# A change to a kernel

A Trainium2 kernel in raw Bass. Each change is traced through the code before it is run; then its result is given, and at the end why.

## The inputs

From the reference program:

~~~python
D_MODEL = 1024
BATCH = 1
SEQ = 256
DEPTH = 2
GRID_W = 64
CTX_LEN = 256
HEAD_DIM = 64
ROPE_BASE = 10000.0
NORM_EPS = 1e-6
NEG_INF = -1e30
Q_BLOCK = 128
DIFF_HEADS = 4
DIFF_WIDTH = DIFF_HEADS * 2 * HEAD_DIM
NA_HEADS = 8
NA_WIDTH = NA_HEADS * HEAD_DIM
NA_MAX_ROWS = 8
NA_COLS = 16
AB_Q_COLS = DIFF_WIDTH + NA_WIDTH
AB_IN = 3 * DIFF_WIDTH + 3 * NA_WIDTH
AB_OUT = DIFF_WIDTH + NA_WIDTH
GQA_HEADS = 16
GQA_KV_HEADS = 4
GQA_GROUP = GQA_HEADS // GQA_KV_HEADS
SWA_WINDOW = 128
C_Q_COLS = GQA_HEADS * HEAD_DIM
C_KV_COLS = GQA_KV_HEADS * HEAD_DIM
C_IN = C_Q_COLS + 2 * C_KV_COLS
FFN_HIDDEN = (8 * D_MODEL + 3 * 256 - 1) // (3 * 256) * 256
N_EVEN = (DEPTH + 1) // 2
N_ODD = DEPTH // 2
DEPTH_2 = 4
N_MIXERS = 3
MEM_LEN = 256
BLOCK = 128
ROPE_THETA = 10000.0
NEG = -1e30
LN_EPS = 1e-5
RMS_EPS = 1e-6
A_HEADS = 16
A_KV_HEADS = 4
A_HEAD_DIM = 64
A_WINDOW = 128
LRU_WIDTH = D_MODEL
LRU_BLOCKS = 4
LRU_BLOCK_W = LRU_WIDTH // LRU_BLOCKS
LRU_CONV = 4
LRU_C = 8.0
def setup_inputs(seed=0):
    out = dict(first_inputs(seed))
    for name, value in second_inputs(seed + 1).items():
        if name != "x":
            out[name + "_2"] = value
    return out
def setup_inputs(seed=0):
    import zlib
    import numpy as np
    out = dict(_drawn_inputs(seed))
    spreads = {}
    factors = {'norm_g': 8.0,
     'diff_lambda': 8.0,
     'diff_sub_g': 8.0,
     'na_rpb': 8.0,
     'attn_sinks': 8.0,
     'final_g': 5.481,
     'a_sinks_2': 7.629,
     'b_conv_b_2': 8.0,
     'b_b_rgate_2': 38.513,
     'b_b_igate_2': 8.0,
     'c_q_norm_2': 8.0,
     'c_kv_norm_2': 8.0,
     'f_conv_b_2': 8.0}
    for name, (base, spread) in spreads.items():
        noise = np.random.default_rng([zlib.crc32(name.encode()), seed]).standard_normal(out[name].shape)
        drawn = base * np.exp(spread * noise) if base else spread * noise
        out[name] = jnp.asarray(drawn.astype(out[name].dtype))
    for name, factor in factors.items():
        out[name] = (out[name] * factor).astype(out[name].dtype)
    return out
~~~

## The kernel

This version passes the check below. Parts that the changes do not touch are left out, as marked.

~~~python
import math
from contextlib import ExitStack
import numpy as np
import concourse.bass as bass
from concourse import mybir
P = 128
T = 256
D = 1024
KD = D // P
UNIT = 1024
# ... lines 11 to 16 stand in the diff
LOOPS = (FT - 2) // BODY - 1
PEELED = range(2 + BODY * LOOPS, FT)
N_COND = P + 4 * (KD - 1)
EPS_RMS = 1e-6
# ... lines 21 to 46 left out
    at, n = {}, 0
    for name, size in sizes:
        at[name] = n
        n += size
    return at, n
CONSTS = {"cos_ax": 0, "sin_ax": 256, "cos": 512, "sin": 768, "swap": 1024, "ident": 1152,
          "swa": 1280, "causal": 1536, "band1": 2048, "na": 2560}
N_CONSTS = 2560 + 384
def constants():
# ... lines 56 to 59 left out
    half = np.concatenate([inv[:, None] * row, inv[:, None] * col])
# ... lines 61 to 67 left out
    swap = np.zeros((P, P), np.float32)
# ... lines 69 to 91 left out
    at, n = {}, 0
    for name, size in stages:
        at[name] = n
        n += size
    return at, n
UNITS, N_UNITS = unit_bases()
COLS, N_COLS = column_layout()
class Ledger:
    def __init__(self):
        self.at = {}
# ... lines 102 to 105 left out
    def mark(self, semaphore, *event):
        name = self.name_of[id(semaphore)]
        self.count[name] += 1
        self.at[event] = (name, self.count[name])
        return semaphore, 1
    def when(self, *event):
        if event not in self.at:
            if self.final:
                raise KeyError(event)
            return next(iter(self.semaphores.values())), 1
        name, value = self.at[event]
        return self.semaphores[name], value
def write_program(nc, ins, out, ledger):
# ... lines 119 to 123 left out
    mark, when = ledger.mark, ledger.when
    with ExitStack() as ctx:
        def sb(name, cols, dt=fp32):
            return ctx.enter_context(nc.sbuf_tensor(name, [P, cols], dt))
        xt = sb("xt", 8 * 2 * T)
# ... lines 129 to 133 left out
        nbias = sb("nbias", 8 * 384)
        scr = sb("scr", 5120)
        ring_at = nc.sbuf_base
        ring = sb("ring", RING * UNIT)
        ring_low = nc.alloc_sbuf_tensor_at("ring_low", [P, RING * UNIT], fp32r, offset=ring_at)
        ring_high = sb("ring_high", RING * UNIT, fp32r)
        hid_high = sb("hid_high", 2 * T, fp32r)
        hid_low = sb("hid_low", 2 * T, fp32r)
        cols = sb("cols", N_COLS)
        consts = sb("consts", N_CONSTS)
        mods = sb("mods", 2 * 96)
        gains = sb("gains", 2 * 2 * 2 * KD)
        cond = sb("cond_silu", 2 * KD)
        cond4 = sb("cond4", N_COND, fp32r)
        ada_rows = sb("ada_rows", 512)
        ada_cols = sb("ada_cols", 16)
        small = sb("small", 96)
        soft = sb("soft", 112)
        neg_sinks = sb("neg_sinks", 48)
        ones = sb("ones", P)
        mean_of = sb("mean_of", P)
        rstd = sb("rstd", 2 * T)
        var = sb("var", 2 * T)
        sums = qt[:, 0:2 * T]
        banks = [ctx.enter_context(nc.psum_tensor(f"bank{b}", [P, 512], fp32)) for b in range(8)]
        semaphores = {}
        def sem(name):
# ... lines 161 to 166 stand in the diff
        columns_loaded = sem("columns_loaded")
        consts_loaded = sem("consts_loaded")
        x_loaded = sem("x_loaded")
        bias_loaded = sem("bias_loaded")
        mem_loaded = sem("mem_loaded")
        proj_ready = sem("proj_ready")
        stats_ready = sem("stats_ready")
        rot_ready = sem("rot_ready")
        scores_ready = sem("scores_ready")
        probs_t_ready = sem("probs_t_ready")
        attn_ready = sem("attn_ready")
        out_t_ready = sem("out_t_ready")
        gu_ready = sem("gu_ready")
        y_ready = sem("y_ready")
        act_done = sem("act_done")
        dve_done = sem("dve_done")
        dve_step = sem("dve_step")
        conv_base = sem("conv_base")
        conv_step = sem("conv_step")
        tanh_ready = sem("tanh_ready")
        glu_half = sem("glu_half")
        hid_value = sem("hid_value")
        hid_rounded = sem("hid_rounded")
        hid_ready = sem("hid_ready")
        stored = sem("stored")
        ledger.begin(semaphores)
# ... lines 193 to 208 left out
        def V(tile, c0, c1, width=D):
# ... lines 210 to 212 left out
        def const(name, n, at=0):
            return consts[:, CONSTS[name] + at:CONSTS[name] + at + n]
        def sq(k):
            return scr[:, T * k:T * (k + 1)]
        def sq2(k):
            return scr[:, 2 * T * k:2 * T * (k + 1)]
# ... lines 219 to 226 left out
        def whole(buffer, u):
            return buffer[:, UNIT * (u % RING):UNIT * (u % RING + 1)]
# ... lines 229 to 250 left out
        HALF_RB, HALF_IB = 8, 16
        LRU_C, LRU_NC = 24, 32
        NR, NB, SM, RC, ES, SS, SR = 0, 16, 32, 48, 64, 80, 96
# ... lines 254 to 257 left out
        def item(heads, nk, tiles, stream, dv, diff=None):
# ... lines 259 to 348 left out
        def one(base, s, a, i):
# ... lines 350 to 384 left out
            return FT * FFNS.index(name)
        def conv_index(name):
            return FFNS.index(name) - 3
# ... lines 388 to 406 stand in the diff
                sp.wait_ge(stored, 16 * KD)
            @block.tensor
            def _(pe):
                reader = {}
                state = {"owed": 0}
                def claim(b):
                    if b in reader:
                        pe.wait_ge(*when(*reader.pop(b)))
                def wait_unit(u):
                    pe.wait_ge(unit_ready, u + 1)
                def release(mm):
                    if state["owed"]:
                        mm.then_inc(unit_used, 1)
# ... lines 420 to 424 left out
                def wait_high(u):
                    pe.wait_ge(unit_high, u + 1)
# ... lines 427 to 432 left out
                def project(st, u0, n_tiles, src, n, depth=KD, ready=None, base=0, per_unit=1, after=None):
                    width = P * per_unit
                    opened = 0
                    if ready and per_unit == 1:
                        opened = min(3, n_tiles)
                        for k in range(depth):
                            pe.wait_ge(*when(*ready(k)))
                            for m in range(opened):
# ... lines 441 to 443 left out
                                one, mm = product(banks[m][:, 0:n], unit(u0 + m, k * width, P), src(k), k == 0,
# ... lines 445 to 474 left out
                def project_v(st, u0, n_groups, src, tok_tiles, depth=KD, width=T, units=2):
                    n = 0
                    per = depth // units
                    for j in range(n_groups):
# ... lines 479 to 481 left out
                        for t in range(tok_tiles):
                            b = n % 4
                            claim(b)
                            for k in range(depth):
                                one, mm = product(banks[b][:, 0:width], src(k, t),
                                                  unit(u + k // per, (k % per) * width, width), k == 0, k == depth - 1)
                                release(one)
                            mm.then_inc(*mark(proj_ready, st, "v", n))
                            reader[b] = (st, "vout", n)
                            n += 1
# ... lines 492 to 520 stand in the diff
                    pe.wait_ge(*when(st, "out", m))
                    pe.matmul(banks[b][:, 0:T], const("swap", P), turned(slot + m), start=True, stop=True
                              ).then_inc(*mark(rot_ready, st, "rot", m))
                    reader[b] = (st, "rope", m)
                def stats(st, tiles=KD):
                    for k in range(tiles):
                        if k == 0:
                            claim(7)
                        pe.wait_ge(*when(st, "sq", k))
                        mm = pe.matmul(banks[7][:, T:2 * T], ones[:, :], sq(k), start=(k == 0),
                                       stop=(k == tiles - 1), skip_group_check=True)
                    mm.then_inc(*mark(stats_ready, st, "stats"))
# ... lines 533 to 538 left out
                def spread(st):
                    for name, b, at in (("mean", 7, 0), ("scale", 6, 6)):
# ... lines 541 to 545 left out
                        mm.then_inc(*mark(stats_ready, st, name + "_row"))
# ... lines 547 to 578 left out
                def stats_both(st, part=range(KD)):
                    for k in part:
                        if k == 0:
                            claim(7)
                        pe.wait_ge(*when(st, "sq", k))
                        mm = pe.matmul(banks[7][:, :], ones[:, :], sq2(k), start=(k == 0), stop=(k == KD - 1))
                    if k == KD - 1:
                        mm.then_inc(*mark(stats_ready, st, "stats"))
                        reader[7] = (st, "statsread")
                def stats_summed(st, n=T):
                    squares = banks[7][:, 2 * T - n:2 * T]
                    last = KD - 1
                    def after(m):
# ... lines 592 to 595 left out
                        pe.matmul(squares, ones[:, :], sums[:, 2 * T - n:2 * T], start=True, stop=False,
                                  skip_group_check=True)
                        pe.wait_ge(*when(st, "sq", last))
                        pe.matmul(squares, ones[:, :], (sq if n == T else sq2)(last), start=False, stop=True,
                                  skip_group_check=True).then_inc(*mark(stats_ready, st, "stats"))
# ... lines 601 to 678 left out
                                                  o_sb(s, width * i + P * o, P), const("ident", P))
# ... lines 680 to 714 left out
                def ffn(name, src, ready):
                    u0, base = UNITS[name], ffn_base(name)
# ... lines 717 to 723 left out
                    def gate_up(r, t, halves=(0, 1)):
                        if t >= 2:
                            pe.wait_ge(hid_ready, r * BODY + (base + t - 1))
                        for half in halves:
# ... lines 728 to 730 left out
                            for k in range(KD):
                                one = product_high(out, unit(u, k * P, P), src(k), k == 0)
# ... lines 733 to 738 left out
                    def down(r, t, first=False, last=False):
# ... lines 740 to 742 left out
                        for mo in range(KD):
                            one, mm = product(banks[mo // 2][:, T * (mo % 2):T * (mo % 2) + T], unit(u, P * mo, P),
# ... lines 745 to 750 left out
                    for k in range(KD):
                        pe.wait_ge(*when(*ready(k)))
                        for m in range(3):
                            if k == 0:
                                wait_unit(u0 + m)
                            one, mm = product(banks[4 + m // 2][:, T * (m % 2):T * (m % 2) + T], unit(u0 + m, k * P, P),
                                              src(k), k == 0 and m != 1, k == KD - 1, skip_group_check=True)
                            if (k == 0 and m == 0) or (k == KD - 1 and m):
                                one.then_inc(unit_used, 1)
# ... lines 760 to 770 left out
                        gate_up(0, t)
                        if t < FT - 2:
                            down(0, t - 1)
# ... lines 774 to 788 stand in the diff
                project("ab", UNITS["ab"], 16, split(0, 2 * T), 2 * T, ready=lambda k: ("n01", "h", k), after=turn_ab)
                project_v("ab", UNITS["ab"] + 16, 4, tokens(0, 2 * T), 4)
                ab_needs = [("ab", "rope", m) for m in ROT0] + [("ab", "out", 15), ("ab", "vout", 15)]
# ... lines 792 to 819 left out
                for l in range(LAYERS2):
# ... lines 821 to 834 left out
                    elif kind == 1:
# ... lines 836 to 838 left out
                        for n in range(16):
# ... lines 840 to 845 left out
                            for k in range(2):
                                if g == 0:
                                    pe.wait_ge(*when(st, "usplit", 2 * (m // 2) + k))
                                one, mm = product(banks[b][:, 0:T],
# ... lines 850 to 858 left out
                    else:
# ... lines 860 to 871 left out
                        for n in range(4):
# ... lines 873 to 875 left out
                            for k in range(2):
                                one, mm = product(banks[n][:, :], tokens(0)(4 + k, t), unit(u, 512 * k, 512),
# ... lines 878 to 893 left out
                            ready=lambda k, l=l: (f"x{l}t", "o", k // 2),
                            after=stats_tokens(f"ln{l}1", xin))
                    ffn(f"f{l}", split(0), lambda k, l=l: (f"ln{l}1", "x", k))
# ... lines 897 to 904 stand in the diff
                        v = fed[0]
                        act.wait_ge(loaded[v % RING], 16 * (v // RING + 1))
                        act.activation(whole(ring_high, v), whole(ring, v), ACT.Copy).then_inc(unit_high, 1)
                        fed[0] += 1
                def evacuate(st, tiles, dst, u0, per_unit=1, scale=1.0):
                    for m in tiles:
# ... lines 911 to 913 left out
                        act.activation(d, banks[m % 4][:, 0:d.shape[1]], ACT.Copy, scale=scale
                                       ).then_inc(*mark(act_done, st, "out", m))
                def context_half(st, tiles, dst, u0, scale=1.0):
                    for m in tiles:
                        feed(u0 + m)
                        act.wait_ge(*when(st, "proj", m))
                        act.activation(dst(m)[:, T:2 * T], banks[m % 4][:, T:2 * T], ACT.Copy, scale=scale
                                       ).then_inc(*mark(act_done, st, "half", m))
# ... lines 922 to 924 left out
                def high_of(st, event, src, s=0, tiles=KD, at=0):
                    for k in range(tiles):
                        act.wait_ge(*when(st, event, k))
                        act.activation(hi(at + k, s), src(k), ACT.Copy).then_inc(*mark(act_done, st, "high", k))
                def gelu(st, tiles, u0):
                    for i, m in enumerate(tiles):
                        feed(u0 + i)
# ... lines 932 to 946 stand in the diff
                        if u0 is not None:
                            feed(u0 + k)
                        act.wait_ge(*when(st, "z", k))
                        act.activation(sq(k), src(k), ACT.Square).then_inc(*mark(act_done, st, "sq", k))
                def root(st, n=T):
                    act.wait_ge(*when(st, "var"))
                    act.activation(rstd[:, 0:n], var[:, 0:n], ACT.Sqrt).then_inc(*mark(act_done, st, "root"))
                def squares_ffn(st):
                    for k in range(KD):
                        act.wait_ge(*when(st, "z", k))
                        if k == KD // 2:
                            act.activation(banks[4][:, 0:T], X(k, 0), ACT.Copy).then_inc(*mark(act_done, st, "zheld"))
                        act.activation(banks[5][:, 0:T] if k == KD // 2 else sq(k), X(k, 0), ACT.Square
                                       ).then_inc(*mark(act_done, st, "sq", k))
                def token_root(st):
# ... lines 962 to 969 stand in the diff
                            act.wait_ge(*when(st + "1", "z", k))
                        act.activation(sq2(k), X2(k), ACT.Square).then_inc(*mark(act_done, st, "sq", k))
                def shifted(st, l, part, s, tiles=range(KD)):
                    for k in tiles:
                        act.wait_ge(*when(st, "t", k))
                        act.activation(hi(k, s), tmp(k), ACT.Identity, bias=mod(l, part, k, s)
                                       ).then_inc(*mark(act_done, st, "high", k))
                def shifted_both(st, l, part):
                    for k in range(KD):
                        for s in range(2):
                            act.wait_ge(*when(f"{st}{s}", "t", k))
                            act.activation(hi(k, s), tmp(k, s), ACT.Identity, bias=mod(l, part, k, s)
                                           ).then_inc(*mark(act_done, f"{st}{s}", "high", k))
                def affine(st, i):
                    for k in range(KD):
                        bias = col("ln_b", KD * i + k)
                        act.wait_ge(*when(st, "t", k))
                        act.activation(hi(k, 0), tmp(k), ACT.Identity, bias=bias
                                       ).then_inc(*mark(act_done, st, "high", k))
                        act.activation(X(k, 0), tmp(k), ACT.Identity, bias=bias
                                       ).then_inc(*mark(act_done, st, "value", k))
                def attention(st, items, ada=None, late=None):
# ... lines 992 to 995 left out
                    def exps(s, a):
# ... lines 997 to 1002 left out
                        for i in range(2):
                            b, at = score_bank(s, a, i, shallow)
                            act.activation(probs(s, a, i, d, shallow), banks[b][:, at:at + d["nk"][i]], ACT.Exp,
                                           bias=one(NB, s, a, i), scale=-1.0, accum_out=one(SM, s, a, i)
# ... lines 1007 to 1018 left out
                    def out_high(s):
                        d = items[s]
                        if not d["diff"]:
                            act.wait_ge(*when(st, "ot", s))
                            act.activation(tiles_in(high, d), in_bank(turn[s, "ot"], len(d["tiles"])), ACT.Copy
                                           ).then_inc(*mark(act_done, st, "ohigh", s))
                        else:
# ... lines 1026 to 1030 left out
                            a.then_inc(*mark(act_done, "sub", "ss", m, h))
                    def sub_scale(n):
                        d = diff_pair(n)
                        act.wait_ge(*when("sub", "rstd"))
# ... lines 1035 to 1038 left out
                        a.then_inc(*mark(act_done, "sub", "scaled", n))
                    def sub_high(n):
                        act.wait_ge(*when("sub", "ot", n))
                        act.activation(tiles_in(high, diff_pair(n)), in_bank(turn["sub", n], 2), ACT.Identity,
                                       scale=small[:, 1:2]).then_inc(*mark(act_done, "sub", "high", n))
                    def ada_rest(slot):
                        if ada_fill(ada, slot):
                            group, u, stage = ada_fill(ada, slot)
# ... lines 1047 to 1053 stand in the diff
                        for a in range(2):
                            exps(s, a)
                    for s in range(last + 1):
# ... lines 1057 to 1076 left out
                        if st == "at0" and s == SUB_ROOT:
                            act.wait_ge(*when("sub", "var"))
# ... lines 1079 to 1084 left out
                def ffn(name, aside=None):
                    base = ffn_base(name)
                    u0 = UNITS[name]
# ... lines 1088 to 1090 left out
                    def tile(r, n, fed_ahead=False):
# ... lines 1092 to 1102 left out
                        else:
                            l = conv_index(name)
                            for half in range(2):
                                w = COLS["f_conv_w"] + (3 * l + 2) * 2 * FT + FT * half + n
                                bb = COLS["f_conv_b"] + l * 2 * FT + FT * half + n
                                act.activation(conv_buf(n, half), b[:, T * half:T * (half + 1)], ACT.Identity,
                                               scale=cols[:, bass.ds(r * BODY + w, 1)],
                                               bias=cols[:, bass.ds(r * BODY + bb, 1)]).then_inc(conv_base, 1)
# ... lines 1111 to 1113 left out
                            act.activation(tanh_buf(n, True), conv_buf(n, 0), ACT.Tanh, scale=0.5).then_inc(tanh_ready, 1)
                        feed_tile([5])
                        if n == FT - 1:
                            act.wait_ge(unit_used, u0 + 3 * FT - 2)
                        act.wait_ge(hid_value, r * BODY + (base + n + 1))
                        act.activation(hid_split(n)[0], hid(n), ACT.Copy).then_inc(hid_rounded, 1)
# ... lines 1120 to 1125 left out
                    with act.Fori(0, LOOPS) as r:
                        for n in range(2, 2 + BODY):
                            tile(r, n)
# ... lines 1129 to 1153 stand in the diff
                evacuate("ab", range(12, 16), lambda m: K2(m - 8), UNITS["ab"])
                feed(UNITS["ada0b"] - 2)
                attention("at0", steps_at0(), ada=ADA0)
                squares_both("f0", u0=UNITS["ab_out"])
                root("f0", 2 * T)
# ... lines 1159 to 1168 left out
                act.dma_start(vt[:, 0:KD * T], ins["mem"]).then_inc(mem_loaded, 16)
# ... lines 1170 to 1175 left out
                for k in range(KD):
                    act.activation(hi(k, 0), vt[:, T * k:T * (k + 1)], ACT.Copy).then_inc(*mark(act_done, "mem", "high", k))
# ... lines 1178 to 1183 left out
                for l in range(LAYERS2):
# ... lines 1185 to 1190 left out
                    elif kind == 1:
# ... lines 1192 to 1197 left out
                        for g in range(2):
                            half = HALF_RB if g == 0 else HALF_IB
# ... lines 1200 to 1252 left out
            def _(dve):
                steps_done = [0]
                def link(ins):
                    steps_done[0] += 1
                    ins.then_inc(dve_step, 1)
                    dve.wait_ge(dve_step, steps_done[0])
# ... lines 1259 to 1283 left out
                def gather(st, k, mean=False, n=T):
                    if k == KD - 1:
                        return
                    whole = sums[:, 2 * T - n:2 * T]
# ... lines 1288 to 1343 left out
                def norm_both(st):
                    dve.wait_ge(*when(st, "stats"))
                    dve.tensor_scalar(var[:, :], banks[7][:, :], 1.0 / D, EPS_RMS, ALU.mult, ALU.add
                                      ).then_inc(*mark(dve_done, st, "var"))
                    ledger.at[(st, "statsread")] = ledger.at[(st, "var")]
                    dve.wait_ge(*when(st, "root"))
                def invert(s):
                    link(dve.reciprocal(rstd[:, T * s:T * (s + 1)], rstd[:, T * s:T * (s + 1)]))
                def scaled(st, l, which, s, part, at=0, tiles=range(KD)):
                    first, end = tiles[0], tiles[-1] + 1
                    for k in range(first, end + 2):
                        if k < end:
                            dve.scalar_tensor_tensor(out=tmp(k), in0=X(k, s), scalar=gain(l, which, s, k),
                                                     in1=rstd[:, at:at + T], op0=ALU.mult, op1=ALU.mult
                                                     ).then_inc(*mark(dve_done, st, "t", k))
                        if k >= first + 2:
                            j = k - 2
                            dve.wait_ge(*when(st, "high", j))
# ... lines 1362 to 1373 stand in the diff
                            dve.wait_ge(*when(f"{st}{s}", "high", j))
                            dve.scalar_tensor_tensor(out=lo(j, s), in0=tmp(j, s), scalar=mod(l, part, j, s),
                                                     in1=hi(j, s).bitcast(fp32), op0=ALU.add, op1=ALU.subtract
                                                     ).then_inc(*mark(dve_done, f"{st}{s}", "h", j))
                def low_of(st, event, src, s=0, tiles=KD, at=0, part=None):
                    for k in part or range(tiles):
# ... lines 1380 to 1548 left out
                def ffn(name, aside=None):
                    base = ffn_base(name)
                    def tile(r, n):
# ... lines 1552 to 1579 left out
                        dve.tensor_tensor(l_, hid(n), h.bitcast(fp32), ALU.subtract).then_inc(hid_ready, 1)
# ... lines 1581 to 1589 left out
                def modulations(l, g):
                    dve.wait_ge(*when("ada_colsread", l, g))
                    parts = ada_cols[:, :].rearrange("p (m e s) -> p m e s", e=2, s=2)
                    link(dve.tensor_tensor(sm(88, 0, 8).rearrange("p (m s) -> p m s", s=2), parts[:, :, 0, :],
                                           parts[:, :, 1, :], ALU.add))
                    dst = mods[:, 96 * l + 8 * g:96 * l + 8 * (g + 1)].rearrange("p (m s) -> p m s", s=2)
                    bias = cols[:, COLS["ada_b"] + 48 * l + 4 * g:COLS["ada_b"] + 48 * l + 4 * (g + 1)]
# ... lines 1597 to 1618 stand in the diff
                link(dve.tensor_scalar(cond[:, :], cond[:, :], 0.5, None, ALU.mult))
                parts = cond4[:, 0:4 * KD].rearrange("p (k e s) -> p k e s", e=2, s=2)
                whole_cond = cond[:, :].rearrange("p (k s) -> p k s", s=2)
                link(dve.memset(cond4[:, :].bitcast(fp32), 0.0))
# ... lines 1623 to 1628 stand in the diff
                                                 cols[:, la + 128 * e + 64:la + 128 * e + 128], 1.0, 0.0, ALU.mult,
                                                 ALU.add, small[:, 4 + e:5 + e])
                i.then_inc(*mark(dve_done, "lam_dots"))
                dve.wait_ge(*when("lam_exp"))
                link(dve.tensor_tensor(LAM, small[:, 3:4], small[:, 2:3], ALU.subtract))
                link(dve.tensor_scalar(LAM, LAM, -LAM_INIT, None, ALU.add))
# ... lines 1635 to 1644 left out
                link(dve.tensor_tensor(sm(LRU_C, 0, 8), sm(LRU_NC, 0, 8), sm(80, 0, 8), ALU.add))
                link(dve.tensor_scalar(sm(LRU_NC, 0, 8), sm(LRU_C, 0, 8), 4.0, None, ALU.mult))
                link(dve.tensor_scalar(sm(LRU_C, 0, 8), sm(LRU_C, 0, 8), -4.0, None, ALU.mult))
                link(dve.tensor_scalar(sm(HALF_RB, 0, 8), cols[:, COLS["rgate_b"]:COLS["rgate_b"] + 8], 0.5, None,
# ... lines 1649 to 1665 stand in the diff
                                                 op0=ALU.mult, op1=ALU.add)
                link(i)
                for group, scale in ((ROT0[0:4], -HD ** -0.5), (ROT0[4:8], 1.0)):
                    for m in group:
                        spin("ab", m, (Q2 if m < 8 else K2)(m % 8)[:, 0:T], "_ax", scale=scale, halved=True)
                    for m in group:
# ... lines 1672 to 1716 left out
                    dve.scalar_tensor_tensor(out=X(k, 0), in0=X(k, 0), scalar=col("final_g", k), in1=rstd[:, 0:T],
                                             op0=ALU.mult, op1=ALU.mult).then_inc(*mark(dve_done, "last1", "value", k))
# ... lines 1719 to 1800 left out
                for k in range(KD):
                    ledger.at[("final", "x", k)] = ledger.at.get((f"ln{LAYERS2 - 1}2", "value", k), ("dve_done", 1))
            @block.gpsimd
            def _(pool):
                def low_part(r, u):
# ... lines 1806 to 1817 stand in the diff
        out.update({5 * s + 1 + e: (n, e) for e in range(5)})
    for n, s in shared:
        out.update({5 * s + 1: (n, 0), 5 * s + 3: (n, 1), 5 * s + 6: (n, 2), 5 * s + 8: (n, 3), 5 * s + 10: (n, 4)})
    return out
ADA0 = dict(groups=[(0, g) for g in range(4, 12)] + [(1, g) for g in range(4)], units="ada0b",
            slots=slots(whole=[(0, 0), (1, 1), (2, 2), (3, 3), (6, 8), (7, 9), (8, 10), (9, 11)],
# ... lines 1824 to 1831 left out
def columns_units(w, cols=UC):
# ... lines 1833 to 1847 left out
def weight_units(x):
# ... lines 1849 to 1894 left out
    stream = np.zeros((N_UNITS, P, UNIT), np.float32)
    for name, at in UNITS.items():
        for i, part in enumerate(parts.get(name, [])):
# ... lines 1898 to 1938 left out
    ledger = Ledger()
    for final in (False, True):
        ledger.final = final
        nc = bacc.Bacc("TRN2", target_bir_lowering=False, num_devices=1)
        ins = {n: nc.dram_tensor(f"in_{n}", a.shape, mybir.dt.float32, kind="ExternalInput").ap()
               for n, a in arrays.items()}
# ... lines 1945 to 1949 left out
~~~

## The check

Each version is built for the chip and then run in the instruction-level simulator with its race detector on. The run must end, and the outputs must be finite and agree with the reference within bounds. A version can fail by a data race, a semaphore race, a deadlock, NaN or inf, wrong values, a read of memory that it has not written, or a refusal by the build. The simulator fills memory that was never written with NaN and refuses most reads of bytes that still belong to an earlier tile.

## Change 1, to the kernel above

~~~diff
--- before.py
+++ after.py
@@ -11,6 +11,7 @@
 UC = UNIT // KD
 RING = 6
 AHEAD = 4
+EARLY = 19
 FF = 2816
 FT = FF // P
 BODY = 4
@@ -161,6 +162,8 @@
             semaphores[name] = ctx.enter_context(nc.semaphore(name))
             return semaphores[name]
         loaded = [sem(f"unit_loaded_{s}") for s in range(RING)]
+        first_columns_loaded = sem("first_columns_loaded")
+        ident_loaded = sem("ident_loaded")
         unit_high = sem("unit_high")
         unit_ready = sem("unit_ready")
         unit_used = sem("unit_used")
@@ -388,19 +391,44 @@
         with nc.Block() as block:
             @block.sync
             def _(sp):
-                sp.dma_start(cols[:, :], ins["cols"]).then_inc(columns_loaded, 16)
                 stream = ins["units"]
-                for u in range(RING):
-                    sp.dma_start(whole(ring, u), stream[u]).then_inc(loaded[u], 16)
+                def load(u):
+                    if u >= RING:
+                        sp.wait_ge(unit_used, u + 1 - RING)
+                    sp.dma_start(whole(ring, u), stream[u]).then_inc(loaded[u % RING], 16)
+                def load_columns(c0, c1, semaphore):
+                    sp.dma_start(cols[:, c0:c1], ins["cols"][:, c0:c1]).then_inc(semaphore, 16)
+                def load_consts(c0, c1, semaphore):
+                    sp.dma_start(consts[:, c0:c1], ins["consts"][:, c0:c1]).then_inc(semaphore, 16)
+                def load_x(half):
+                    a = KD * T * half
+                    sp.dma_start(xt[:, a:a + KD * T], ins["x"][:, a:a + KD * T]).then_inc(x_loaded, 16)
+                load_columns(0, COLS["final_g"], first_columns_loaded)
+                for u in range(3):
+                    load(u)
+                load_consts(CONSTS["swap"], CONSTS["swa"], ident_loaded)
+                for u in range(3, 6):
+                    load(u)
+                load_x(0)
+                load(6)
+                load(7)
+                load_x(1)
+                for u in range(8, EARLY + 1):
+                    load(u)
+                load_columns(COLS["final_g"], N_COLS, columns_loaded)
+                load_consts(0, CONSTS["swap"], consts_loaded)
+                load(EARLY + 1)
+                load_consts(CONSTS["swa"], N_CONSTS, consts_loaded)
+                for u in range(EARLY + 2, 4 * RING):
+                    load(u)
                 rounds = N_UNITS // RING
-                with sp.Fori(1, rounds) as r:
+                with sp.Fori(4, rounds) as r:
                     for s in range(RING):
                         sp.wait_ge(unit_used, r * RING + (s + 1 - RING))
                         sp.dma_start(whole(ring, s), stream[bass.ds(r * RING + s, 1), :, :].rearrange("a p n -> p (a n)")
                                      ).then_inc(loaded[s], 16)
                 for u in range(rounds * RING, N_UNITS):
-                    sp.wait_ge(unit_used, u + 1 - RING)
-                    sp.dma_start(whole(ring, u), stream[u]).then_inc(loaded[u % RING], 16)
+                    load(u)
                 for k in range(KD):
                     sp.wait_ge(*when("final", "x", k))
                     sp.dma_start(out[k], X(k, 0)).then_inc(stored, 16)
@@ -492,29 +520,46 @@
                         state["owed"] += units
                 def tokens(s, n=T):
                     return lambda k, t: (hi(k, s, n)[:, P * t:P * (t + 1)], lo(k, s, n)[:, P * t:P * (t + 1)])
-                def ada_products(l, g, u, part=range(4)):
+                def ada_products(l, g, u, part=range(4), b=7):
                     if 0 in part:
-                        claim(7)
+                        claim(b)
                     for e in part:
                         wait_unit(u + e)
                         for kk in range(2):
                             k = 2 * e + kk
                             w = unit(u + e, 512 * kk, 512)
                             c4 = cond4[:, 4 * k:4 * k + P]
-                            one = pe.matmul(banks[7][:, :], c4, w[0], start=(k == 0), stop=False)
-                            mm = pe.matmul(banks[7][:, :], c4, w[1], start=False, stop=(k == KD - 1))
+                            one = pe.matmul(banks[b][:, :], c4, w[0], start=(k == 0), stop=False)
+                            mm = pe.matmul(banks[b][:, :], c4, w[1], start=False, stop=(k == KD - 1))
                             release(one)
                         state["owed"] += 1
                     if 3 in part:
                         mm.then_inc(*mark(proj_ready, "ada", l, g))
-                        reader[7] = ("ada_rows", l, g)
-                def ada_turn(l, g):
+                        reader[b] = ("ada_rows", l, g)
+                def ada_turn(l, g, b=7):
                     pe.wait_ge(*when("ada_rows", l, g))
                     for t in range(4):
-                        mm = pe.transpose(banks[7][:, 4 * t:4 * t + 4], ada_rows[0:4, P * t:P * (t + 1)],
+                        mm = pe.transpose(banks[b][:, 4 * t:4 * t + 4], ada_rows[0:4, P * t:P * (t + 1)],
                                           const("ident", P)[0:4, 0:4])
                     mm.then_inc(*mark(proj_ready, "ada_cols", l, g))
-                    reader[7] = ("ada_colsread", l, g)
+                    reader[b] = ("ada_colsread", l, g)
+                def squares_by_token(st, part):
+                    for k in part:
+                        pe.wait_ge(*when(st, "sq", k))
+                        for i in range(4):
+                            mm = pe.matmul(banks[6][:, i:i + 1], sq2(k)[:, P * i:P * (i + 1)], mean_of[:, 0:1],
+                                           start=(k == 0 and i == 0), stop=(k == KD - 1), skip_group_check=True)
+                        if k == KD - 1:
+                            mm.then_inc(*mark(stats_ready, st, "stats"))
+                            reader[6] = (st, "statsread")
+                def spread_both(st):
+                    claim(7)
+                    pe.wait_ge(*when(st, "scale"))
+                    for i in range(4):
+                        mm = pe.transpose(banks[7][:, P * i:P * (i + 1)], var[:, 8 + i:9 + i].broadcast_to([P, P]),
+                                          const("ident", P))
+                    mm.then_inc(*mark(stats_ready, st, "scale_row"))
+                    reader[7] = (st, "scale_read")
                 def rotate(st, m, slot=0):
                     b = 4 + m % 2
                     claim(b)
@@ -774,15 +819,26 @@
                     for t in range(FT - 3, FT):
                         down(0, t, last=(t == FT - 1))
                     state["owed"] = 1
+                def first_ada(g, part=range(4)):
+                    ada_products(0, g, UNITS["ada0a"] + 4 * g, part=part, b=ADA_BANK[g])
                 pe.wait_ge(*when("cond4"))
                 pe.wait_ge(*when("ones"))
-                for g in range(4):
-                    ada_products(0, g, UNITS["ada0a"] + 4 * g)
-                    if g == 0:
-                        pe.wait_ge(consts_loaded, 16)
-                    ada_turn(0, g)
-                    if g == 1:
-                        stats_both("n0")
+                first_ada(0)
+                first_ada(1, [0])
+                pe.wait_ge(ident_loaded, 16)
+                ada_turn(0, 0, ADA_BANK[0])
+                first_ada(1, [1])
+                squares_by_token("n0", range(4))
+                first_ada(1, [2, 3])
+                squares_by_token("n0", range(4, KD))
+                first_ada(2, [0])
+                ada_turn(0, 1, ADA_BANK[1])
+                first_ada(2, [1, 2, 3])
+                spread_both("n0")
+                first_ada(3, [0])
+                ada_turn(0, 2, ADA_BANK[2])
+                first_ada(3, [1, 2, 3])
+                ada_turn(0, 3, ADA_BANK[3])
                 def turn_ab(m):
                     if m - 3 in ROT0:
                         rotate("ab", m - 3)
@@ -897,8 +953,6 @@
                     stats_ffn(f"ln{l}2", xin)
             @block.scalar
             def _(act):
-                act.dma_start(consts[:, :], ins["consts"]).then_inc(consts_loaded, 16)
-                act.dma_start(xt[:, :], ins["x"]).then_inc(x_loaded, 16)
                 fed = [0]
                 def feed(u, ahead=AHEAD):
                     while fed[0] < min(u + ahead, N_UNITS):
@@ -932,15 +986,14 @@
                         act.wait_ge(*when(st, "proj", i))
                         act.activation(vt[:, 2048 + T * m:2048 + T * (m + 1)], banks[i % 4][:, 0:T],
                                        ACT.Gelu_apprx_tanh).then_inc(*mark(act_done, st, "out", i))
-                def ada_rows_out(l, g, u):
-                    feed(u + 3)
+                def ada_rows_out(l, g, b=7):
                     act.wait_ge(*when("ada", l, g))
-                    act.activation(ada_rows[0:4, :], banks[7][0:4, :], ACT.Copy).then_inc(*mark(act_done, "ada_rows", l, g))
-                def ada_cols_out(l, g):
+                    act.activation(ada_rows[0:4, :], banks[b][0:4, :], ACT.Copy).then_inc(*mark(act_done, "ada_rows", l, g))
+                def ada_cols_out(l, g, b=7):
                     act.wait_ge(*when("ada_cols", l, g))
                     if (l, g) != (0, 0):
                         act.wait_ge(*when("mods", *((l, g - 1) if g else (l - 1, 11))))
-                    act.activation(ada_cols[:, :], banks[7][:, 0:16], ACT.Copy
+                    act.activation(ada_cols[:, :], banks[b][:, 0:16], ACT.Copy
                                    ).then_inc(*mark(act_done, "ada_colsread", l, g))
                 def squares(st, src, tiles=KD, u0=None):
                     for k in range(tiles):
@@ -962,8 +1015,8 @@
                     act.activation(rstd[:, 0:1], mean_of[:, 0:1], ACT.Sqrt)
                     act.wait_ge(*when(st, "var"))
                     act.activation(var[:, 4:6], var[:, 2:4], ACT.Sqrt, scale=-1.0).then_inc(*mark(act_done, st, "root"))
-                def squares_both(st, u0=None):
-                    for k in range(KD):
+                def squares_both(st, u0=None, part=range(KD)):
+                    for k in part:
                         if u0 is not None:
                             feed(u0 + k)
                         if st != "n0":
@@ -1047,7 +1100,8 @@
                             if stage < 3:
                                 feed(u + stage)
                             elif stage == 3:
-                                ada_rows_out(*group, u)
+                                feed(u + 3)
+                                ada_rows_out(*group)
                             else:
                                 ada_cols_out(*group)
                     for s in range(ahead):
@@ -1129,25 +1183,49 @@
                     for n in PEELED:
                         tile(0, n)
                     fed[0] = u0 + 3 * FT + AHEAD - 1
-                act.wait_ge(columns_loaded, 16)
+                def first_rows(g):
+                    ada_rows_out(0, g, ADA_BANK[g])
+                def first_cols(g):
+                    ada_cols_out(0, g, ADA_BANK[g])
+                act.wait_ge(first_columns_loaded, 16)
                 act.activation(cond[:, :], cols[:, COLS["cond"]:COLS["cond"] + 16], ACT.Tanh, scale=0.5
                                ).then_inc(*mark(act_done, "cond_tanh"))
+                act.wait_ge(*when("ones"))
+                act.activation(rstd[:, 0:1], mean_of[:, 0:1], ACT.Sqrt)
+                feed(5, 1)
+                first_rows(0)
+                act.wait_ge(x_loaded, 16)
+                squares_both("n0", part=range(2))
+                first_cols(0)
+                squares_both("n0", part=range(2, 4))
+                feed(7, 1)
+                act.wait_ge(x_loaded, 32)
+                squares_both("n0", part=range(4, KD))
+                feed(8, 1)
+                first_rows(1)
+                feed(9, 1)
+                first_cols(1)
+                feed(10, 1)
+                act.wait_ge(*when("n0", "var"))
+                act.activation(var[:, 4:8], var[:, 0:4], ACT.Sqrt).then_inc(*mark(act_done, "n0", "root"))
+                feed(12, 1)
+                first_rows(2)
+                feed(13, 1)
+                first_cols(2)
+                feed(16, 1)
+                first_rows(3)
+                feed(17, 1)
+                first_cols(3)
+                feed(18, 1)
+                shifted_both("n0", 0, 0)
+                act.wait_ge(columns_loaded, 16)
                 act.wait_ge(*when("lam_dots"))
                 act.activation(small[:, 2:4], small[:, 4:6], ACT.Exp).then_inc(*mark(act_done, "lam_exp"))
                 act.wait_ge(*when("lru_abs"))
                 act.activation(sm(LRU_NC, 0, 8), sm(LRU_C, 0, 8), ACT.Exp).then_inc(*mark(act_done, "lru_exp"))
                 act.wait_ge(*when("lru_exp1"))
                 act.activation(sm(LRU_NC, 0, 8), sm(LRU_C, 0, 8), ACT.Ln).then_inc(*mark(act_done, "lru_ln"))
-                for g in range(4):
-                    ada_rows_out(0, g, UNITS["ada0a"] + 4 * g)
-                    ada_cols_out(0, g)
-                    if g == 0:
-                        act.wait_ge(x_loaded, 16)
-                        squares_both("n0")
-                    if g == 2:
-                        root("n0", 2 * T)
-                        act.dma_start(nbias[:, :], ins["bias"]).then_inc(bias_loaded, 16)
-                shifted_both("n0", 0, 0)
+                act.dma_start(nbias[:, :], ins["bias"]).then_inc(bias_loaded, 16)
                 context_half("ab", range(0, 4), Q2, UNITS["ab"], scale=-HD ** -0.5)
                 evacuate("ab", range(4, 8), Q2, UNITS["ab"], scale=-HD ** -0.5)
                 context_half("ab", range(8, 12), lambda m: K2(m - 8), UNITS["ab"])
@@ -1362,12 +1440,14 @@
                             dve.scalar_tensor_tensor(out=lo(j, s), in0=tmp(j), scalar=mod(l, part, j, s),
                                                      in1=hi(j, s).bitcast(fp32), op0=ALU.add, op1=ALU.subtract
                                                      ).then_inc(*mark(dve_done, st, "h", j))
-                def scaled_both(st, l, which, part):
+                def scaled_both(st, l, which, part, rows=rstd, midway=None):
                     for i in range(2 * KD + 2):
                         k, s = i // 2, i % 2
+                        if midway and i == 3:
+                            midway()
                         if k < KD:
                             dve.scalar_tensor_tensor(out=tmp(k, s), in0=X(k, s), scalar=gain(l, which, s, k),
-                                                     in1=rstd[:, T * s:T * (s + 1)], op0=ALU.mult, op1=ALU.mult
+                                                     in1=rows[:, T * s:T * (s + 1)], op0=ALU.mult, op1=ALU.mult
                                                      ).then_inc(*mark(dve_done, f"{st}{s}", "t", k))
                         if i >= 2:
                             j = k - 1
@@ -1597,22 +1677,25 @@
                     dve.tensor_tensor(dst, sm(88, 0, 8).rearrange("p (m s) -> p m s", s=2),
                                       bias.unsqueeze(2).to_broadcast([P, 4, 2]), ALU.add
                                       ).then_inc(*mark(dve_done, "mods", l, g))
-                def gains_of(l, which):
-                    dve.wait_ge(*when("mods", l, 3 + 6 * which))
+                def gains_of(l, which, k0=0, k1=KD):
+                    dve.wait_ge(*when("mods", l, 1 + (k1 - 1) // 4 + 1 + 6 * which))
                     scale = mods[:, 96 * l + 16 * (1 + 3 * which):96 * l + 16 * (2 + 3 * which)]
-                    g = cols[:, COLS["norm_g"] + 8 * (2 * l + which):COLS["norm_g"] + 8 * (2 * l + which + 1)]
+                    g = cols[:, COLS["norm_g"] + 8 * (2 * l + which) + k0:COLS["norm_g"] + 8 * (2 * l + which) + k1]
                     at = (l * 2 + which) * 2 * KD
                     for s in range(2):
-                        i = dve.scalar_tensor_tensor(out=gains[:, at + KD * s:at + KD * (s + 1)],
-                                                     in0=scale.rearrange("p (k s) -> p k s", s=2)[:, :, s], scalar=1.0,
+                        i = dve.scalar_tensor_tensor(out=gains[:, at + KD * s + k0:at + KD * s + k1],
+                                                     in0=scale.rearrange("p (k s) -> p k s", s=2)[:, k0:k1, s], scalar=1.0,
                                                      in1=g, op0=ALU.add, op1=ALU.mult)
                     link(i)
+                def early_low(u0, u1):
+                    for u in range(u0, u1):
+                        dve.wait_ge(unit_high, u + 1)
+                        dve.tensor_tensor(whole(ring_low, u), whole(ring, u), whole(ring_high, u).bitcast(fp32),
+                                          ALU.subtract).then_inc(unit_ready, 1)
                 link(dve.memset(ones[:, :], 1.0))
                 link(dve.memset(mean_of[:, :], 1.0 / D))
-                dve.wait_ge(columns_loaded, 16)
-                link(dve.tensor_scalar(neg_sinks[:, :], cols[:, COLS["sinks_c"]:COLS["sinks_c"] + 48], -1.0, None,
-                                       ALU.mult))
                 ledger.at[("ones",)] = ("dve_step", steps_done[0])
+                dve.wait_ge(first_columns_loaded, 16)
                 dve.wait_ge(*when("cond_tanh"))
                 link(dve.scalar_tensor_tensor(out=cond[:, :], in0=cond[:, :], scalar=1.0,
                                               in1=cols[:, COLS["cond"]:COLS["cond"] + 16], op0=ALU.add, op1=ALU.mult))
@@ -1623,6 +1706,32 @@
                 link(dve.tensor_copy(parts[:, :, 0, :], whole_cond))
                 dve.tensor_tensor(parts[:, :, 1, :], whole_cond, parts[:, :, 0, :].bitcast(fp32), ALU.subtract
                                   ).then_inc(*mark(dve_done, "cond4"))
+                early_low(0, 7)
+                modulations(0, 0)
+                early_low(7, 10)
+                dve.wait_ge(*when("n0", "stats"))
+                dve.tensor_scalar(var[:, 0:4], banks[6][:, 0:4], 0.0, EPS_RMS, ALU.max, ALU.add
+                                  ).then_inc(*mark(dve_done, "n0", "var"))
+                ledger.at[("n0", "statsread")] = ledger.at[("n0", "var")]
+                modulations(0, 1)
+                early_low(10, 12)
+                dve.wait_ge(*when("n0", "root"))
+                dve.reciprocal(var[:, 8:12], var[:, 4:8]).then_inc(*mark(dve_done, "n0", "scale"))
+                early_low(12, 14)
+                modulations(0, 2)
+                gains_of(0, 0, 0, 4)
+                early_low(14, 17)
+                dve.wait_ge(*when("n0", "scale_row"))
+                def rest_of_gains():
+                    early_low(17, 18)
+                    modulations(0, 3)
+                    gains_of(0, 0, 4, KD)
+                    early_low(18, EARLY)
+                scaled_both("n0", 0, 0, 0, rows=banks[7], midway=rest_of_gains)
+                ledger.at[("n0", "scale_read")] = ledger.at[("n01", "t", KD - 1)]
+                dve.wait_ge(columns_loaded, 16)
+                link(dve.tensor_scalar(neg_sinks[:, :], cols[:, COLS["sinks_c"]:COLS["sinks_c"] + 48], -1.0, None,
+                                       ALU.mult))
                 la = COLS["diff_lambda"]
                 for e in range(2):
                     i = dve.tensor_tensor_reduce(rstd[:, 64 * e:64 * e + 64], cols[:, la + 128 * e:la + 128 * e + 64],
@@ -1649,17 +1758,8 @@
                                        ALU.mult))
                 link(dve.tensor_scalar(sm(HALF_IB, 0, 8), cols[:, COLS["igate_b"]:COLS["igate_b"] + 8], 0.5, None,
                                        ALU.mult))
-                modulations(0, 0)
-                modulations(0, 1)
-                norm_both("n0")
-                invert(0)
-                invert(1)
-                modulations(0, 2)
-                modulations(0, 3)
-                gains_of(0, 0)
-                scaled_both("n0", 0, 0, 0)
                 dve.wait_ge(bias_loaded, 16)
-                dve.wait_ge(consts_loaded, 16)
+                dve.wait_ge(consts_loaded, 32)
                 for h in range(8):
                     b = nbias[:, 384 * h:384 * (h + 1)]
                     i = dve.scalar_tensor_tensor(out=b, in0=b, scalar=-1.0, in1=const("na", 384),
@@ -1806,12 +1906,16 @@
                     pool.wait_ge(unit_high, r * RING + (u + 1))
                     pool.tensor_tensor(whole(ring_low, u), whole(ring, u), whole(ring_high, u).bitcast(fp32),
                                        ALU.subtract).then_inc(unit_ready, 1)
-                with pool.Fori(0, N_UNITS // RING) as r:
+                pool.wait_ge(unit_ready, EARLY)
+                for u in range(EARLY, 4 * RING):
+                    low_part(0, u)
+                with pool.Fori(4, N_UNITS // RING) as r:
                     for u in range(RING):
                         low_part(r, u)
                 for u in range(N_UNITS // RING * RING, N_UNITS):
                     low_part(0, u)
 ROT0 = [0, 1, 2, 3, 8, 9, 10, 11]
+ADA_BANK = [3, 4, 5, 3]
 def slots(whole, shared):
     out = {}
     for n, s in whole:
~~~

### Trace

1. Hunks in order.
   - `EARLY = 19`, and semaphores `first_columns_loaded` and `ident_loaded`.
   - Sync queue: `cols`, `consts` and `xt` are loaded in pieces between units; units 0..23 are unrolled; the loop starts at 4.
   - PE: ada products and turns take a bank `b`; new `squares_by_token` (bank 6) and `spread_both` (bank 7); new opening order over `ADA_BANK = [3, 4, 5, 3]`.
   - ACT: its const and x DMAs go; explicit feeds; `var[:, 4:8]` root; the bias DMA moves later.
   - DVE: `early_low` for units 0..18, `scaled_both` reading bank 7, split gains, later neg_sinks and lambda work.
   - Pool: starts at unit 19.

2. Unit stream. Does every ring reuse still wait? `load(u)` waits `unit_used >= u - 5`. ACT waits `16 * (v // RING + 1)` on the slot's semaphore, and DVE waits `unit_high >= u + 1`. For unit 6, load waits for 1, given by the first product of unit 1, after unit 0's products in PE order. For unit 18, load waits for 13, given at unit 13's product. DVE's write of `ring_low` slot 0 for unit 6 is thus behind PE's reads of unit 0. Unit 23 waits 18, and the loop at r=4, s=0 waits 24 + 1 - 6 = 19, so the numbering joins.

3. `unit_ready` has two writers, DVE then Pool. `pool.wait_ge(unit_ready, EARLY)` needs all 19 DVE increments before Pool adds any. The Pool then covers 19..23 and the loop 24 onward. No wait on it can be met by the wrong engine.

4. Deadlock, first part. `feed(5, 1)` splits units 0..5. DVE makes lows 0..5 and stops at 6. PE does units 0..3, then 4, and turns group 0 after `ident_loaded`. ACT's `first_rows(0)` needs only units 0..3, and `first_cols(0)` needs that turn. Then `feed(7, 1)` gives 6 and 7, whose loads need counts 1 and 2. DVE finishes 6, does `modulations(0, 0)` from the columns already copied, then 7. PE's squares 0..3 were issued by ACT before `feed(7, 1)`, and 4..7 come before `first_rows(1)`. No cycle so far.

5. Deadlock, middle. DVE's `early_low(7, 10)` gets 8 before `first_rows(1)` and 9 after it. PE's `ada_turn(0, 1)` needs unit 8 and those rows. ACT's wait on `var` needs lows through 9, all fed. Unit 10 is fed before the wait; 11 and 12 after the root. DVE then passes 10 and 11, makes `scale`, and passes 12. `first_rows(2)` needs 9..11, and PE's `spread_both` needs `scale`, so both proceed.

6. Deadlock, end. `first_cols(2)` needs unit 12 and mods (0, 1). `feed(16, 1)` needs `unit_used` 11, reached at product 11. `first_rows(3)` needs 13..15, from `early_low(12, 14)` and `early_low(14, 17)`; between them `gains_of(0, 0, 0, 4)` waits for mods index 1 + 0 + 1 = 2, already made. In `scaled_both`, i=2 waits for ACT's high, which follows `first_cols(3)` and `feed(18, 1)`; at i=3 the midway call finds units 17 and 18 fed and columns 3 copied. Gains 4..7 are first needed at i=8. `project` opens units 16..18, all ready; unit 19 comes through ACT's `feed(16)` in `context_half`. SP's `load(20)` needs 15, reached at product 15, so the remaining consts arrive. This closes.

7. PSUM. Do the four token columns of bank 6 accumulate properly? Only `k == 0 and i == 0` starts. The Trainium skill's PSUM page says a start clears the whole bank's bits in the written quadrants, so columns 1..3 overwrite at k=0 and add later; no other product starts in bank 6. The means use 1/D, then epsilon, root and reciprocal: the same scale as before. `spread_both` lays 128 tokens per column block, matching `rows[:, T * s:T * (s + 1)]`.

8. Bank owners. Group 3 claims bank 3 with `("ada_colsread", 0, 0)`; each turn waits for its rows copy. Bank 7 is claimed later through `("n0", "scale_read")`, set to the last `t` of s=1, the final DVE read of the bank. `scaled_both` takes one PSUM tensor and one SBUF tensor, which VectorE permits.

9. Scratch and constants. `ones` is recorded after both linked memsets, so ACT's table warm-up reads a written `mean_of`. `var[:, 8:12]` is waited by PE through `scale`. `const("ident")` and `swap` lie in 1024..1280, loaded under `ident_loaded`; the others are behind `consts_loaded >= 32`, the total of both DMAs. The column order is left out, so whether `cond`, `ada_b` and `norm_g` precede `final_g` cannot be checked here.

10. `x_loaded`. Both `load_x(0)` and `load_x(1)` add 16 to it, and ACT first does `act.wait_ge(x_loaded, 16)`, then reads half 0 in `squares_both("n0", part=range(2))`. Is the second transfer kept back until that wait has passed? Between them stand only `load(6)` and `load(7)`, waiting `unit_used` 1 and 2. Those are met at PE's products of units 1 and 2.

11. ACT reaches its 16-wait after `first_rows(0)`, which needs product 3 as well. So `load_x(1)` can be issued before ACT has waited, and nothing on SP waits for `load_x(0)`. The Trainium skill's DMA page says completion is not FIFO per issuing engine, and that two DMAs in flight on one semaphore can meet a partial total with increments of both. The 16 can then be 8 + 8, with half 0 not all landed. Later the 32-wait is a complete total, but the first tiles have been squared already.

12. Does another wait cover half 0? ACT's earlier waits on units and ada rows concern different DMAs. The old code had one x DMA and one wait of 16. `loaded[s]`, by contrast, never has two transfers in flight, since the next waits for PE's use of the last.

13. Weighing. The schedule, banks and arithmetic hold on the printed lines. The fault left is the 16-wait on `x_loaded` that increments of two unordered DMAs can meet. The doubt is whether the detector takes transfers of one SP queue as ordered; if it does, the version should pass. The forecast is a semaphore race at that wait.

Verdict before the run: it fails with a semaphore race (chance of passing: 40 in 100).

### Result

The version failed with a semaphore race.

~~~text
SemaphoreRace: Activation (I-15855) waits for semaphore $113 x_loaded >= 16, which can be met by SP (I-61) (incremented it to 16) and also by SP (I-66) (incremented it to 32): on hardware the wait may pass after either.
~~~

## Trying a fix

Steps 10 and 11 found this. Activation's I-15855 is the wait for `x_loaded >= 16`; SP's I-61 and I-66 are `load_x(0)` and `load_x(1)`, bringing totals 16 and 32. Each half needs its own semaphore; `consts_loaded` awaits its full 32, so it stays.

~~~diff
--- before.py
+++ after.py
@@ -171,4 +171,5 @@
         consts_loaded = sem("consts_loaded")
         x_loaded = sem("x_loaded")
+        x_rest_loaded = sem("x_rest_loaded")
         bias_loaded = sem("bias_loaded")
         mem_loaded = sem("mem_loaded")
@@ -403,5 +404,5 @@
                 def load_x(half):
                     a = KD * T * half
-                    sp.dma_start(xt[:, a:a + KD * T], ins["x"][:, a:a + KD * T]).then_inc(x_loaded, 16)
+                    sp.dma_start(xt[:, a:a + KD * T], ins["x"][:, a:a + KD * T]).then_inc((x_loaded, x_rest_loaded)[half], 16)
                 load_columns(0, COLS["final_g"], first_columns_loaded)
                 for u in range(3):
@@ -1200,5 +1201,5 @@
                 squares_both("n0", part=range(2, 4))
                 feed(7, 1)
-                act.wait_ge(x_loaded, 32)
+                act.wait_ge(x_rest_loaded, 16)
                 squares_both("n0", part=range(4, KD))
                 feed(8, 1)
~~~

Each semaphore now receives one transfer and is awaited at its whole total of 16, so neither wait can be met by the other half. No queue order changes, so no new deadlock is expected. One more semaphore is used. The remaining risk is a later race or wrong value that the first stop hid, or a wait on `x_loaded` in a left-out line; the printed waits show neither. Chance of passing: 77 in 100.

The patched version passed the check.

The run confirms that one semaphore per half removes the race and that nothing it hid fails this check; the patched version was not run on a chip. The patch cures the fault: each wait is the whole total of one transfer, with no transfer held back and no part of the change lost. "Each half needs its own semaphore" is too strong: an SP wait for 16 before `load_x(1)` would also order the increments.

## Why change 1 failed

Deciding rule: a partial count on a semaphore shared by two transfers in flight does not say which has landed. The DMA page of the Trainium skill states it. Before the change a single x DMA stood against a wait for its whole count.

A run on a chip could go wrong: the page reports stale partitions from such counts in one test program on trn2, and each engine adds its +1 independently. This kernel was not run on a chip.

The trace in hindsight. The forecast was right, and steps 10 and 11 decided it. The result settles the doubt in step 13 for this pair: the detector does not take the increments of these two transfers of one SP queue on `x_loaded` as ordered.

Step 2 leaned on the left-out rest of `release`, and step 6 on `UNITS["ab"]` being 16, which is not printed. Step 9 named its own gap, the column order.

To carry over. When one DMA is split into two on the same semaphore, check that any wait below the full total comes before the second transfer can be issued, or that the second is issued only after the first has landed; otherwise add such an order, wait for the full total, or give each piece its own semaphore.
